# A change to a kernel

A Trainium2 kernel in raw Bass. Each change is traced through the code before it is run; then its result is given, and at the end why.

## The inputs

From the reference program:

~~~python
D_MODEL = 1024
BATCH = 1
SEQ = 512
DEPTH = 2
RG_WIDTH = 1024
RG_BLOCKS = 16
RG_BLOCK_DIM = RG_WIDTH // RG_BLOCKS
CONV_WIDTH = 4
RG_C = 8.0
SB_HEADS = 8
SB_HEAD_DIM = 64
SB_WIDTH = SB_HEADS * SB_HEAD_DIM
FOX_HEADS = 8
FOX_HEAD_DIM = 64
FOX_WIDTH = FOX_HEADS * FOX_HEAD_DIM
N_BRANCHES = 3
D_FF = 2816
Q_BLOCK = 128
N_SUBLAYERS = 3
EPS = 1e-6
IN_SIZES = (RG_WIDTH, RG_WIDTH, 3 * SB_WIDTH, 3 * FOX_WIDTH, FOX_HEADS, N_BRANCHES * D_MODEL)
N_IN = sum(IN_SIZES)
kernel_name = "hybrid_rglru_stickbreak_fox_macaron_adaln"
_drawn_inputs = setup_inputs
def setup_inputs(seed: int = 0) -> dict:
    key = jax.random.key(seed)
    ks = jax.random.split(key, 32)
    f32 = jnp.float32
    L, D = DEPTH, D_MODEL
    def nrm(k, shape, fan_in, mult=1.0):
        return jax.random.normal(k, shape, f32) * (mult * fan_in ** -0.5)
    def gain(k, shape):
        return 1.0 + 0.01 * jax.random.normal(k, shape, f32)
    def small(k, shape):
        return 0.01 * jax.random.normal(k, shape, f32)
    a_c = jax.random.uniform(ks[12], (L, RG_WIDTH), f32, 0.9, 0.999)
    a = a_c ** (1.0 / RG_C)
    rg_lam = jnp.log(a) - jnp.log1p(-a)
    return {
        "x": jax.random.normal(ks[0], (BATCH, SEQ, D), f32),
        "c": jax.random.normal(ks[1], (BATCH, D), f32),
        "ffn1_norm": gain(ks[2], (L, D)),
        "ffn1_w1": nrm(ks[3], (L, D, D_FF), D),
        "ffn1_w3": nrm(ks[4], (L, D, D_FF), D),
        "ffn1_w2": nrm(ks[5], (L, D_FF, D), D_FF),
        "mix_norm": gain(ks[6], (L, D)),
        "w_in": nrm(ks[7], (L, D, N_IN), D),
        "conv_w": nrm(ks[8], (L, CONV_WIDTH, RG_WIDTH), CONV_WIDTH),
        "conv_b": small(ks[9], (L, RG_WIDTH)),
        "rg_wa": nrm(ks[10], (L, RG_BLOCKS, RG_BLOCK_DIM, RG_BLOCK_DIM), RG_BLOCK_DIM),
        "rg_ba": small(ks[11], (L, RG_WIDTH)),
        "rg_wx": nrm(ks[13], (L, RG_BLOCKS, RG_BLOCK_DIM, RG_BLOCK_DIM), RG_BLOCK_DIM),
        "rg_bx": small(ks[14], (L, RG_WIDTH)),
        "rg_lam": rg_lam,
        "fox_bf": jax.random.uniform(ks[15], (L, FOX_HEADS), f32, 2.0, 5.0),
        "merge_b": small(ks[16], (L, N_BRANCHES * D)),
        "w_rg": nrm(ks[17], (L, RG_WIDTH, D), RG_WIDTH),
        "w_sb": nrm(ks[18], (L, SB_WIDTH, D), SB_WIDTH),
        "w_fox": nrm(ks[19], (L, FOX_WIDTH, D), FOX_WIDTH),
        "w_o": nrm(ks[20], (L, D, D), D),
        "ffn2_norm": gain(ks[21], (L, D)),
        "ffn2_w1": nrm(ks[22], (L, D, D_FF), D),
        "ffn2_w3": nrm(ks[23], (L, D, D_FF), D),
        "ffn2_w2": nrm(ks[24], (L, D_FF, D), D_FF),
        "ada_w": nrm(ks[25], (L, D, N_SUBLAYERS * 3 * D), D, 0.1),
        "ada_b": small(ks[26], (L, N_SUBLAYERS * 3 * D)),
        "final_norm": gain(ks[27], (D,)),
        "final_ada_w": nrm(ks[28], (D, 2 * D), D, 0.1),
        "final_ada_b": small(ks[29], (2 * D,)),
    }
def setup_inputs(seed=0):
    import zlib
    import numpy as np
    out = dict(_drawn_inputs(seed))
    spreads = {}
    factors = {'ffn1_norm': 8.0,
     'mix_norm': 7.141,
     'rg_ba': 40.046,
     'rg_bx': 32.16,
     'merge_b': 25.251,
     'ffn2_norm': 27.759,
     'final_norm': 39.027,
     'final_ada_b': 4.052,
     'conv_b': 5.665}
    for name, (base, spread) in spreads.items():
        noise = np.random.default_rng([zlib.crc32(name.encode()), seed]).standard_normal(out[name].shape)
        drawn = base * np.exp(spread * noise) if base else spread * noise
        out[name] = __import__('jax').numpy.asarray(drawn.astype(out[name].dtype))
    for name, factor in factors.items():
        out[name] = (out[name] * factor).astype(out[name].dtype)
    return out
~~~

## The kernel

This version passes the check below. Parts that the changes do not touch are left out, as marked.

~~~python
from contextlib import ExitStack
import concourse.bass as bass
from concourse import mybir
F32 = mybir.dt.float32
F32R = mybir.dt.float32r
ALU = mybir.AluOpType
ACT = mybir.ActivationFunctionType
AX = mybir.AxisListType
P = 128
D = 1024
T = 512
DEPTH = 2
DFF = 2816
KD = D // P
KF = DFF // P
UB = 8
# ... lines 17 to 21 left out
HALF = (slice(0, T // 2), slice(T // 2, T))
NEG = -(2.0 ** 100)
FFN_UNITS = 2 * KF + KF * KD // UB
U_FFN = (0, FFN_UNITS + 88)
# ... lines 26 to 30 left out
UNITS = 2 * FFN_UNITS + 88
AHEAD = 3
RAW, RING = 2, 4
# ... lines 34 to 64 left out
V_CONVW = 96
V_CONVB, V_BA, V_BX, V_LAM = 128, 136, 144, 152
V_MERGEB = 160
# ... lines 68 to 89 left out
    def __init__(self, sem, per_layer, before=0):
        self.sem, self.per_layer, self.before = sem, per_layer, before
    def at(self, l, k):
        count = l * self.per_layer + (k + self.before)
        assert count > 0
        return count
def trunk(nc, w_units, ada_w, vecs, wf_in, wab, c_rows, x_in, out):
    with ExitStack() as ctx:
        def sb(name, shape, dt=F32):
            return ctx.enter_context(nc.sbuf_tensor(name, shape, dt))
        def sig(name, per_layer=0, before=0):
            return Signal(ctx.enter_context(nc.semaphore(name)), per_layer, before)
        x = sb("x", [P, KD, T])
        h_hi = sb("h_hi", [P, KD, T], F32R)
        h_lo = sb("h_lo", [P, KD, T], F32R)
        raw = [sb(f"raw{i}", [P, UB, P]) for i in range(RAW)]
        w_base = nc.sbuf_base
        w_hi = [sb(f"w_hi{i}", [P, UB, P], F32R) for i in range(RING)]
        w_lo = [sb(f"w_lo{i}", [P, UB, P], F32R) for i in range(RING)]
# ... lines 109 to 117 left out
        mod = sb("mod", [P, 72])
        nscale = sb("nscale", [P, 3, KD])
        gatec = sb("gatec", [P, KD])
# ... lines 121 to 135 left out
        def at(name, offset, shape, dt=F32):
            size = 4
            for s in shape[1:]:
                size *= s
            assert offset + size <= ARENA, (name, offset + size)
            return nc.alloc_sbuf_tensor_at(name, shape, dt, offset=base + offset)
# ... lines 142 to 144 left out
        tmp = [at(f"tmp{i}", 98304 + 2048 * i, [P, T]) for i in range(4)]
# ... lines 146 to 159 left out
        part = at("part", 49152, [P, KD, T])
# ... lines 161 to 189 left out
        bank = [ctx.enter_context(nc.psum_tensor(f"bank{i}", [P, T], F32))[:, :] for i in range(4)]
        bank45 = ctx.enter_context(nc.psum_tensor("bank45", [P, 2 * T], F32))
# ... lines 192 to 200 left out
        raw_loaded = [sig(f"raw_loaded{i}", 16 * UNITS // RAW, -16) for i in range(RAW)]
# ... lines 202 to 210 left out
        unit_hi = sig("unit_hi", UNITS)
        unit_lo = sig("unit_lo", UNITS)
        unit_done = sig("unit_done", UNITS)
        ada_done = sig("ada_done", 72, 16)
        mod_set = sig("mod_set", 3)
        nscale_set = sig("nscale_set", 3)
        gate_set = sig("gate_set", 3)
        x_ready = sig("x_ready", 28)
        sq_ready = sig("sq_ready", 28)
        sqsum_ready = sig("sqsum_ready", 25)
        half_done = sig("half_done", 4)
        sumsq = sig("sumsq", 6)
# ... lines 223 to 229 stand in the diff
        g_ready = sig("g_ready", 2 * KF)
        gh_ready = sig("gh_ready", 2 * KF)
        gl_ready = sig("gl_ready", 2 * KF)
# ... lines 233 to 314 left out
        def _(sp):
            def load_unit(l, u):
# ... lines 317 to 319 left out
                sp.dma_start(raw[u % RAW][:, :, :], w_units[l * UNITS + u]).then_inc(raw_loaded[u % RAW].sem, 16)
# ... lines 321 to 369 left out
        def _(gp):
# ... lines 371 to 385 left out
            def lo(l, u):
                gp.wait_ge(unit_hi.sem, unit_hi.at(l, u + 1))
                s = u % RING
                nc.gpsimd.tensor_tensor(w_lo[s][:, :, :], raw[u % RAW][:, :, :], w_hi[s][:, :, :].bitcast(F32),
                                        ALU.subtract).then_inc(unit_lo.sem, 1)
            def wab_lo_part(l, c):
                gp.wait_ge(wabh.sem, wabh.at(l, c + 1))
                nc.gpsimd.tensor_tensor(wab_lo[c % 2][:, :, :], wab_raw[:, c, :, :],
                                        wab_hi[c % 2][:, :, :].bitcast(F32), ALU.subtract).then_inc(wabl.sem, 1)
            def first_lo(u):
# ... lines 396 to 398 left out
                nc.gpsimd.tensor_tensor(dst[:, :, :], src[:, :, :], hi[:, :, :].bitcast(F32),
                                        ALU.subtract).then_inc(unit_lo.sem, 1)
            def first_xr(k):
                if k >= 2:
                    gp.wait_ge(hf_0.sem, k - 1)
                nc.gpsimd.tensor_tensor(tmp[k % 2][:, :], x[:, k, :], rstd[:, :], ALU.mult).then_inc(xr_0.sem, 1)
# ... lines 405 to 424 left out
        def _(act):
            A = nc.scalar.activation
            def tick(l, u):
                n = u + AHEAD
                if l * UNITS + n >= DEPTH * UNITS:
                    return
                if l == 0 and n in EXTRA:
                    return
                slot = n % RAW
                act.wait_ge(raw_loaded[slot].sem, raw_loaded[slot].at(l, 16 * (n // RAW + 1)))
                act.wait_ge(unit_done.sem, unit_done.at(l, n - RING + 1))
                A(w_hi[n % RING][:, :, :], raw[slot][:, :, :], ACT.Copy).then_inc(unit_hi.sem, 1)
# ... lines 437 to 447 left out
            def first_h(k):
                shift, scale = mod[:, k:k + 1], nscale[:, 0, k:k + 1]
                act.wait_ge(ada_done.sem, G0 * k + 2)
                A(shift, shift, ACT.Identity, bias=vec[:, V_ADAB + k:V_ADAB + k + 1]).then_inc(mod_0.sem, 1)
                A(scale, mod[:, KD + k:KD + k + 1], ACT.Identity, bias=spc[:, 5, k:k + 1],
                  scale=vec[:, V_NORM1 + k:V_NORM1 + k + 1]).then_inc(mod_0.sem, 1)
# ... lines 454 to 457 left out
                A(h_hi[:, k, :], tmp[k % 2][:, :], ACT.Identity, bias=shift, scale=scale).then_inc(hh_0.sem, 1)
                if k >= 2:
                    act.wait_ge(hl_0.sem, k - 1)
                A(bank[6 + k % 2][:, :], tmp[k % 2][:, :], ACT.Identity, bias=shift, scale=scale).then_inc(hf_0.sem, 1)
            def square(l, m, n, h=None):
                cols = slice(0, T) if h is None else HALF[h]
                if m >= 0:
                    act.wait_ge(x_ready.sem, x_ready.at(l, X_AT(m, n, h)))
                if n >= 3:
                    act.wait_ge(sqsum_ready.sem, sqsum_ready.at(l, SQ_BASE[m] + n - 2))
                dst = sqsum if n == 0 else bank[RS] if n == KD - 1 and h == 0 else tmp[n % 2]
                A(dst[:, cols], x[:, n, cols], ACT.Square).then_inc(sq_ready.sem, 1)
            def norm(l, m, h):
                act.wait_ge(sumsq.sem, sumsq.at(l, 2 * m + h + 1))
                A(rstd[:, HALF[h]], bank[BS][:, HALF[h]], ACT.Ln, bias=eps_col[:, 0:1], scale=1.0 / D)\
                    .then_inc(ln_ready.sem, 1)
                act.wait_ge(ln_ready.sem, ln_ready.at(l, 2 * m + h + 1))
                A(bank[RS][:, HALF[h]], rstd[:, HALF[h]], ACT.Exp, scale=-0.5).then_inc(rstd_ready.sem, 1)
            def h_round(l, m, group, h, between={}):
                act.wait_ge(nscale_set.sem, nscale_set.at(l, m + 1))
# ... lines 478 to 490 stand in the diff
                u0 = U_FFN[s]
                for f in range(KF):
                    if f:
                        tick(l, u0 + 2 * f)
                    tick(l, u0 + 2 * f + 1)
# ... lines 496 to 500 left out
                    A(tmp[f % 2][:, :], bank[2 * (f % 2)][:, :], ACT.Silu).then_inc(silu_ready.sem, 1)
                tick(l, u0 + 2 * KF)
                g_round(l, s, KF - 1)
                u = 2 * KF + 1
                for n in range(KD - 1):
                    while u < 2 * KF + ((n + 1) * KF + UB - 1) // UB:
                        tick(l, u0 + u)
                        u += 1
                    square(l, 2 * s, n)
                nc.scalar.preload_act_table_set("natural_log_exp_and_others")
                square(l, 2 * s, KD - 1, 0)
                norm(l, 2 * s, 0)
                tick(l, u0 + FFN_UNITS - 2)
            def g_round(l, s, f):
                act.wait_ge(g_ready.sem, g_ready.at(l, s * KF + f + 1))
                A(g_hi[:, f, :], tmp[2 + f % 2][:, :], ACT.Copy).then_inc(gh_ready.sem, 1)
            def rg_1(l, c):
# ... lines 518 to 523 left out
                A(xa[c % 2][:, :], bank[2 * (c % 2)][:, :], ACT.Identity, bias=vec[:, V_CONVB + c:V_CONVB + c + 1],
                  scale=vec[:, V_CONVW + 24 + c:V_CONVW + 25 + c]).then_inc(xa0_ready.sem, 1)
# ... lines 526 to 535 left out
            def rg_2(l, c0, nxt):
# ... lines 537 to 539 left out
                for c in both:
                    s, b = c % 2, 4 + 2 * (c % 2)
                    act.wait_ge(unit_done.sem, unit_done.at(l, U_GATE0(c) + 1))
                    A(part[:, c, :], bank[2 * s + 1][:, :], ACT.Sigmoid,
                      bias=vec[:, V_MERGEB + c:V_MERGEB + c + 1]).then_inc(sg0_ready.sem, 1)
# ... lines 545 to 552 left out
                for c in both:
# ... lines 554 to 558 left out
                    A(gt[c % 2][:, :], gr[c % 2][:, :], ACT.Tanh, scale=pos_sp[:, c:c + 1]).then_inc(t_ready.sem, 1)
                nc.scalar.preload_act_table_set("natural_log_exp_and_others")
                for c in both:
                    act.wait_ge(t_ready.sem, t_ready.at(l, c + 1))
                    A(gr[c % 2][:, :], gr[c % 2][:, :], ACT.Exp, scale=neg_sp[:, c:c + 1]).then_inc(a_ready.sem, 1)
                if c0 == 0:
# ... lines 565 to 567 left out
                    A(fx_b[:, :], fx_b[:, :], ACT.Exp, scale=-1.0).then_inc(fx_act.sem, 1)
                    act.wait_ge(fx_act.sem, fx_act.at(l, 2))
                    A(fx_b[:, :], fx_b[:, :], ACT.Ln, bias=one_col[0:HEADS, 0:1]).then_inc(fx_act.sem, 1)
# ... lines 571 to 575 left out
            def q_round(l, p):
# ... lines 577 to 582 left out
                A(q_hi[:, :], bank[QKV_BANK(p, 0)][:, :], ACT.Copy, scale=HD ** -0.5).then_inc(qh.sem, 1)
# ... lines 584 to 607 left out
            def sb_1(l, p, e):
# ... lines 609 to 618 left out
                A(e_f[e][:, :], e_f[e][:, :], ACT.Exp, scale=-1.0).then_inc(exp_ready.sem, 1)
                act.wait_ge(exp_ready.sem, exp_ready.at(l, n + 1))
                for part in PART:
                    A(e_f[e][:, part], e_f[e][:, part], ACT.Ln, bias=one_col[:, 0:1]).then_inc(lnp_ready.sem, 1)
# ... lines 623 to 627 left out
            def fx_1(l, p, e):
                n = 2 * (p - 4) + e
                act.wait_ge(max_ready.sem, max_ready.at(l, TT * n + TT))
                for i in range(TT):
                    b, o = FX_AT[i]
                    A(e_f[e][:, 512 * b + o:512 * b + o + P * (i + 1)], bank[ZB[e][b]][:, o:o + P * (i + 1)], ACT.Exp,
                      bias=negmax[:, e, i:i + 1], accum_out=psums[:, e, i:i + 1]).then_inc(p_ready.sem, 1)
# ... lines 635 to 652 left out
            def gate(l, kind, n):
# ... lines 654 to 659 left out
                A((sg1 if kind == GATE1 else sg2)[n % 4][:, :], bank[GATE_BANK(kind, n)][:, :], ACT.Sigmoid,
                  bias=vec[:, col:col + 1]).then_inc(sg_ready.sem, 1)
# ... lines 662 to 664 left out
            def merge(l, n):
                tick(l, U_T(COMB, n))
                act.wait_ge(mx_step.sem, mx_step.at(l, 4 * n + 4))
                A(mx_hi[:, n, :], part[:, n, :], ACT.Copy).then_inc(mxh.sem, 1)
# ... lines 669 to 674 left out
            for n in range(KD):
# ... lines 676 to 679 left out
                A((tmp[n % 2] if n else sqsum)[:, :], x[:, n, :], ACT.Square).then_inc(sq_0.sem, 1)
# ... lines 681 to 684 left out
            A(rstd[:, :], bank[BS][:, :], ACT.Ln, bias=eps_col[:, 0:1], scale=1.0 / D).then_inc(ln_0.sem, 1)
            act.wait_ge(ln_0.sem, 1)
            A(rstd[:, :], rstd[:, :], ACT.Exp, scale=-0.5).then_inc(rstd_0.sem, 1)
# ... lines 688 to 693 left out
                             (nones_r[:, :], cst[0][:, 0:128]), (mask_sb[:, :], cst[1][:, 128:256]),
                             (mask_fx[:, :], cst[1][:, 256:384]), (pick[:, :], ident[:, 0:HEADS])):
                A(dst, src, ACT.Copy).then_inc(consts_v.sem, 1)
            act.wait_ge(consts_v.sem, 6)
# ... lines 698 to 711 stand in the diff
                act.wait_ge(wf_zero.sem, 1)
                A(wf_hi, wf_raw[:, :, :], ACT.Copy).then_inc(wfh.sem, 1)
                act.wait_ge(sp_step.sem, sp_step.at(l, 1))
                A(spc[:, 1, :], spc[:, 0, :], ACT.Exp).then_inc(sp_exp.sem, 1)
# ... lines 716 to 723 left out
                for p in range(4):
                    tick(l, U_WRG(2 * p))
# ... lines 726 to 761 left out
                for n in range(KD - 1):
                    tick(l, U_WO + n)
                    if n % 2 == 1:
                        square(l, 1, n - 1)
                        square(l, 1, n)
                nc.scalar.preload_act_table_set("natural_log_exp_and_others")
                square(l, 1, KD - 2, 0)
                square(l, 1, KD - 1, 0)
                norm(l, 1, 0)
                tick(l, U_WO + KD - 1)
# ... lines 772 to 778 stand in the diff
                ffn(l, 1)
            act.wait_ge(nscale_set.sem, nscale_set.at(DEPTH, 0))
            for h in range(2):
                if h:
                    norm(DEPTH, -1, 1)
                for k in range(KD):
                    act.wait_ge(xr_ready.sem, xr_ready.at(DEPTH, 8 * h + k + 1))
                    t = fin[k // 2][:, k % 2, HALF[h]]
                    A(t, t, ACT.Identity, bias=mod[:, k:k + 1], scale=nscale[:, 0, k:k + 1]).then_inc(fin_ready.sem, 1)
                if h == 0:
                    square(DEPTH - 1, 2, KD - 1, 1)
        @block.vector
        def _(dve):
            V = nc.vector
            def ada_tile(l, a):
                col = (a + 16) % 72
                dve.wait_ge(ada_loaded[a % 2].sem, ada_loaded[a % 2].at(l, 16 * (a // 2 + 1)))
                V.tensor_tensor_reduce(ada[a % 2][:, :], ada[a % 2][:, :], c_act[:, :], 1.0, 0.0, ALU.mult, ALU.add,
                                       mod[:, col:col + 1]).then_inc(ada_done.sem, 1)
            def mod_bias(l, a1, c0, c1):
                dve.wait_ge(ada_done.sem, ada_done.at(l, a1))
                V.tensor_tensor(mod[:, c0:c1], mod[:, c0:c1], vec[:, V_ADAB + c0:V_ADAB + c1],
                                ALU.add).then_inc(mod_set.sem, 1)
            def scale_col(l, k, vnorm, group):
                dve.wait_ge(mod_set.sem, mod_set.at(l, k))
                V.scalar_tensor_tensor(out=nscale[:, group, :], in0=mod[:, 24 * group + 8:24 * group + 16], scalar=1.0,
                                       in1=vec[:, vnorm:vnorm + 8], op0=ALU.add,
                                       op1=ALU.mult).then_inc(nscale_set.sem, 1)
            def gate_col(l, s, group, half):
                V.tensor_scalar(gatec[:, :], mod[:, 24 * group + 16:24 * group + 24], 1.0, half, ALU.add,
                                ALU.mult).then_inc(gate_set.sem, 1)
                dve.wait_ge(gate_set.sem, gate_set.at(l, s + 1))
            def square_add(l, m, n, h=None):
                if n == 0:
                    return
                cols = slice(0, T) if h is None else HALF[h]
                done = SQ_BASE[m] + X_AT(m, n, h) - X_BASE[m] - 1
                dve.wait_ge(sq_ready.sem, sq_ready.at(l, X_AT(m, n, h)))
                if n > 1:
                    dve.wait_ge(sqsum_ready.sem, sqsum_ready.at(l, done - 1))
# ... lines 819 to 836 stand in the diff
                        between[k]()
                rest(KD - 1)
            def x_add(bnk, n, cols=slice(0, T)):
                V.scalar_tensor_tensor(out=x[:, n, cols], in0=bnk[:, cols], scalar=gatec[:, n:n + 1], in1=x[:, n, cols],
                                       op0=ALU.mult, op1=ALU.add).then_inc(x_ready.sem, 1)
            def ffn(l, s):
                u0 = U_FFN[s]
                tiles = (lambda u: [u] if u < 56 else []) if s == 0 else (
                    lambda u: [56 + u - 6] if 6 <= u < 22 else [])
                def gl(f):
                    dve.wait_ge(gh_ready.sem, gh_ready.at(l, s * KF + f + 1))
                    V.tensor_tensor(g_lo[:, f, :], tmp[2 + f % 2][:, :], g_hi[:, f, :].bitcast(F32),
                                    ALU.subtract).then_inc(gl_ready.sem, 1)
                for f in range(KF):
# ... lines 851 to 856 left out
                    V.tensor_tensor(tmp[2 + f % 2][:, :], tmp[f % 2][:, :], bank[2 * (f % 2) + 1][:, :],
                                    ALU.mult).then_inc(g_ready.sem, 1)
# ... lines 859 to 888 left out
            def last_half(l, s):
                dve.wait_ge(unit_done.sem, unit_done.at(l, U_FFN[s] + FFN_UNITS))
                x_add(bank[7], KD - 1, HALF[1])
            def rg_1(l, c):
                s = c % 2
                dve.wait_ge(xa0_ready.sem, xa0_ready.at(l, c + 1))
                for j in range(3):
                    if j:
                        dve.wait_ge(conv.sem, conv.at(l, 3 * c + j))
                    V.scalar_tensor_tensor(out=xa[s][:, 3 - j:T], in0=bank[2 * s][:, 0:T - 3 + j],
                                           scalar=vec[:, V_CONVW + 8 * j + c:V_CONVW + 8 * j + c + 1],
                                           in1=xa[s][:, 3 - j:T], op0=ALU.mult, op1=ALU.add).then_inc(conv.sem, 1)
# ... lines 901 to 905 left out
                V.tensor_tensor(xa_lo[s][:, :], xa[s][:, :], xa_hi[s][:, :].bitcast(F32),
                                ALU.subtract).then_inc(xal.sem, 1)
            def rg_2(l, c0):
# ... lines 909 to 913 left out
                for c in both:
                    s = c % 2
                    dve.wait_ge(a_ready.sem, a_ready.at(l, c + 1))
                    V.tensor_tensor(asq[s][:, :], gr[s][:, :], gr[s][:, :], ALU.mult).then_inc(asq_ready.sem, 1)
                    dve.wait_ge(asq_ready.sem, asq_ready.at(l, c + 1))
                    V.scalar_tensor_tensor(out=gt[s][:, :], in0=asq[s][:, :], scalar=1.0, in1=gt[s][:, :], op0=ALU.add,
                                           op1=ALU.mult).then_inc(s_ready.sem, 1)
                def recur(c):
# ... lines 922 to 924 left out
                    V.tensor_tensor(gi[s][:, :], gt[s][:, :], gi[s][:, :], ALU.mult).then_inc(u_ready.sem, 1)
# ... lines 926 to 930 left out
                    V.tensor_tensor(gel[g][:, :], gel[g][:, :], gt[s][:, :], ALU.mult).then_inc(ya_ready.sem, 1)
# ... lines 932 to 934 left out
                    V.tensor_tensor(ya_lo[:, c, :], gel[g][:, :], ya_hi[:, c, :].bitcast(F32),
                                    ALU.subtract).then_inc(yal.sem, 1)
# ... lines 937 to 944 left out
            def softplus_lambda(l):
# ... lines 946 to 966 left out
                V.scalar_tensor_tensor(out=spc[:, 0, :], in0=spc[:, 4, :], scalar=2.0, in1=spc[:, 5, :],
                                       op0=ALU.mult, op1=ALU.add).then_inc(sp_exp.sem, 1)
                dve.wait_ge(sp_exp.sem, sp_exp.at(l, 2))
                V.tensor_scalar(neg_sp[:, :], spc[:, 0, :], -8.0, None, ALU.mult).then_inc(sp_set.sem, 1)
                V.tensor_scalar(pos_sp[:, :], spc[:, 0, :], 8.0, None, ALU.mult).then_inc(sp_set.sem, 1)
# ... lines 972 to 978 left out
            def forget_2(l):
                dve.wait_ge(fx_act.sem, fx_act.at(l, 1))
                V.memset(decay[:, :].bitcast(F32), 0.0).then_inc(nch.sem, 1)
                V.tensor_scalar(fx_a[:, :], fx_a[:, :], -1.0, 0.0, ALU.mult, ALU.max).then_inc(fx_step.sem, 1)
# ... lines 983 to 990 left out
                V.tensor_tensor(decay[QUAD:QUAD + HEADS, :], fx_c[:, :], decay[0:HEADS, :].bitcast(F32),
                                ALU.subtract).then_inc(ncl.sem, 1)
            def q_rest(l, p):
                dve.wait_ge(qh.sem, qh.at(l, p + 1))
                V.scalar_tensor_tensor(out=q_lo[:, :], in0=bank[QKV_BANK(p, 0)][:, :], scalar=HD ** -0.5,
                                       in1=q_hi[:, :].bitcast(F32), op0=ALU.mult,
                                       op1=ALU.subtract).then_inc(ql.sem, 1)
            def k_rest(l, p):
                dve.wait_ge(kh.sem, kh.at(l, p + 1))
                V.tensor_tensor(k_lo[:, :], bank[QKV_BANK(p, 1)][:, :], k_hi[:, :].bitcast(F32),
                                ALU.subtract).then_inc(kl.sem, 1)
# ... lines 1002 to 1011 left out
            def sb_softplus(l, p, e):
                n = 2 * p + e
                for h, part in enumerate(PART):
                    dve.wait_ge(lnp_ready.sem, lnp_ready.at(l, 2 * n + h + 1))
                    for c in ((1, 2), (0,))[h]:
                        o, w = CHUNK[c]
                        V.scalar_tensor_tensor(out=e_f[e][:, o:o + w], in0=bank[ZB[e][c]][:, 0:w], scalar=0.0,
                                               in1=e_f[e][:, o:o + w], op0=ALU.max,
                                               op1=ALU.add).then_inc(softplus.sem, 1)
                    done = 7 * n + (2, 5)[h]
                    dve.wait_ge(softplus.sem, softplus.at(l, done))
                    V.tensor_copy(e_hi[e][:, part], e_f[e][:, part]).then_inc(softplus.sem, 1)
                    dve.wait_ge(softplus.sem, softplus.at(l, done + 1))
                    V.tensor_tensor(e_lo[e][:, part], e_f[e][:, part], e_hi[e][:, part].bitcast(F32),
                                    ALU.subtract).then_inc(softplus.sem, 1)
            def sb_split(l, p, e):
# ... lines 1028 to 1031 left out
                V.tensor_tensor(e_lo[e][:, :], e_f[e][:, :], e_hi[e][:, :].bitcast(F32),
                                ALU.subtract).then_inc(el.sem, 1)
# ... lines 1034 to 1041 left out
            def fx_norm(l, p, e):
# ... lines 1043 to 1046 left out
                for i in range(TT):
                    b, o = FX_AT[i]
                    t = e_f[e][:, 512 * b + o:512 * b + o + P * (i + 1)]
                    V.tensor_scalar(t, t, rsums[:, e, i:i + 1], None, ALU.mult).then_inc(pn_ready.sem, 1)
            def fx_split(l, p, e):
                n = 2 * (p - 4) + e
                dve.wait_ge(ph.sem, ph.at(l, 3 * n + 3))
                for c, (o, w) in enumerate(CHUNK):
                    V.tensor_tensor(e_lo[e][:, o:o + w], bank[ZB[e][c]][:, 0:w], e_hi[e][:, o:o + w].bitcast(F32),
                                    ALU.subtract).then_inc(pl.sem, 1)
            def y_rest(l, p):
                dve.wait_ge(ybh.sem, ybh.at(l, p + 1))
                hi, lo = (ys_hi, ys_lo) if p < 4 else (yf_hi, yf_lo)
                V.tensor_tensor(lo[:, p % 4, :], bank[7][:, :], hi[:, p % 4, :].bitcast(F32),
                                ALU.subtract).then_inc(ybl.sem, 1)
            def first_part(l, n):
# ... lines 1063 to 1065 left out
                V.tensor_tensor(part[:, n, :], part[:, n, :], bank[7][:, :], ALU.mult).then_inc(part_ready.sem, 1)
            def merge(l, n):
# ... lines 1068 to 1072 left out
                for g in range(2):
                    V.tensor_tensor(sg[g][:, :], sg[g][:, :], bank[4 + 2 * (n % 2) + g][:, :],
                                    ALU.mult).then_inc(mx_step.sem, 1)
                for g in range(2):
                    dve.wait_ge(mx_step.sem, mx_step.at(l, 4 * n + (1, 3)[g]))
                    V.tensor_tensor(part[:, n, :], part[:, n, :], sg[g][:, :], ALU.add).then_inc(mx_step.sem, 1)
                dve.wait_ge(mxh.sem, mxh.at(l, n + 1))
                V.tensor_tensor(mx_lo[:, n, :], part[:, n, :], mx_hi[:, n, :].bitcast(F32),
                                ALU.subtract).then_inc(mxl.sem, 1)
# ... lines 1082 to 1084 left out
            def first_ada(k):
                dve.wait_ge(ada0_loaded[k].sem, 16)
                for i in range(G0):
                    V.tensor_tensor_reduce(ada0[k][:, i, :], ada0[k][:, i, :], bank45[:, :], 1.0, 0.0, ALU.mult,
                                           ALU.add, mod[:, KD * i + k:KD * i + k + 1]).then_inc(ada_done.sem, 1)
            def first_rest(k):
                dve.wait_ge(hf_0.sem, k + 1)
                V.tensor_tensor(h_lo[:, k, :], bank[6 + k % 2][:, :], h_hi[:, k, :].bitcast(F32),
                                ALU.subtract).then_inc(hl_0.sem, 1)
            for n in range(1, KD):
# ... lines 1095 to 1097 left out
                V.tensor_tensor(sqsum[:, :], sqsum[:, :], tmp[n % 2][:, :], ALU.add).then_inc(sqsum_0.sem, 1)
            dve.wait_ge(vec_loaded.sem, 16)
            V.scalar_tensor_tensor(out=spc[:, 5, :], in0=vec[:, V_ADAB + KD:V_ADAB + 2 * KD], scalar=1.0,
                                   in1=vec[:, V_NORM1:V_NORM1 + KD], op0=ALU.add, op1=ALU.mult).then_inc(gb_0.sem, 1)
            dve.wait_ge(silu_c.sem, 1)
            dve.wait_ge(c_wide.sem, 1)
            first_ada(0)
            for k in range(1, KD):
                first_ada(k)
                first_rest(k - 1)
# ... lines 1108 to 1118 stand in the diff
                                ALU.subtract).then_inc(wfl.sem, 1)
                softplus_lambda(l)
                rg_1(l, 0)
                rg_1(l, 1)
# ... lines 1123 to 1155 left out
                for n in range(KD - 2):
                    dve.wait_ge(unit_done.sem, unit_done.at(l, U_WO + n + 1))
                    x_add(bank[n % 4], n)
                    square_add(l, 1, n)
                for n in (KD - 2, KD - 1):
                    dve.wait_ge(half_done.sem, half_done.at(l, n - KD + 4))
                    x_add(bank[WO_LAST[0][n - KD + 2]], n, HALF[0])
                    square_add(l, 1, n, 0)
                def second_adds():
                    dve.wait_ge(unit_done.sem, unit_done.at(l, U_WO + KD))
                    for n in (KD - 2, KD - 1):
                        x_add(bank[WO_LAST[1][n - KD + 2]], n, HALF[1])
# ... lines 1168 to 1175 stand in the diff
                for k in range(KD):
                    V.tensor_tensor(fin[k // 2][:, k % 2, HALF[h]], x[:, k, HALF[h]], bank[RS][:, HALF[h]],
                                    ALU.mult).then_inc(xr_ready.sem, 1)
                if h == 0:
                    last_half(DEPTH - 1, 1)
                    square_add(DEPTH - 1, 2, KD - 1, 1)
        @block.tensor
        def _(pe):
            def mm3(o, wh, wl, xh, xl, start, stop):
                nc.tensor.matmul(o, wh, xh, start=start, stop=False, skip_group_check=True)
                nc.tensor.matmul(o, wh, xl, start=False, stop=False, skip_group_check=True)
                return nc.tensor.matmul(o, wl, xh, start=False, stop=stop, skip_group_check=True)
            def unit(l, u, bnk, hi, lo):
                s = u % RING
                pe.wait_ge(unit_lo.sem, unit_lo.at(l, u + 1))
                for k in range(KD):
                    i = mm3(bnk, w_hi[s][:, k, :], w_lo[s][:, k, :], hi[:, k, :], lo[:, k, :], k == 0, k == KD - 1)
                i.then_inc(unit_done.sem, 1)
            def pair(l, u, b0, b1, hi, lo, ready=None):
# ... lines 1195 to 1197 left out
                else:
                    tiles = [(w_hi[(u + j) % RING], w_lo[(u + j) % RING]) for j in range(2)]
                for k in range(KD):
                    if ready:
                        pe.wait_ge(ready.sem, ready.at(l, k + 1))
                    for (wh, wl), b in zip(tiles, (b0, b1)):
                        i = mm3(bank[b][:, :], wh[:, k, :], wl[:, k, :], hi[:, k, :], lo[:, k, :], k == 0,
                                k == KD - 1)
# ... lines 1206 to 1235 stand in the diff
                for k in range(KD):
                    part(1, k, (0, 1))
                    if k >= 4:
                        part(1, k - 4, (2, 3))
                for k in range(KD - 4, KD):
                    part(1, k, (2, 3))
            def sum_squares(l, m, h):
# ... lines 1243 to 1245 left out
                nc.tensor.matmul(bank[BS][:, HALF[h]], ones_r[:, :].bitcast(F32), sqsum[:, HALF[h]], start=h == 0,
                                 stop=True, skip_group_check=True).then_inc(sumsq.sem, 1)
            def first_h(k, js):
                if js[0] == 0:
                    pe.wait_ge(hh_0.sem, k + 1)
                for j in js:
                    for w in (w_hi, w_lo):
                        if k == 0:
                            pe.wait_ge((unit_hi if w is w_hi else unit_lo).sem, j + 1)
                        nc.tensor.matmul(bank[j][:, :], w[j][:, k, :], h_hi[:, k, :], start=k == 0 and w is w_hi,
# ... lines 1256 to 1263 left out
            def ffn(l, s):
# ... lines 1265 to 1284 left out
                for b in range((KD - 1) * KF):
# ... lines 1286 to 1293 left out
                    sl = (2 * KF + u0 + u) % RING
# ... lines 1295 to 1301 left out
                for h in range(2):
                    for k in range(KF):
# ... lines 1304 to 1308 left out
                        sl = (2 * KF + u0 + u) % RING
# ... lines 1310 to 1326 left out
            def scores(l, p):
# ... lines 1328 to 1356 left out
                def add(dst, left, right):
# ... lines 1358 to 1457 left out
            for l in range(DEPTH):
# ... lines 1459 to 1518 left out
                for kind, n in TAIL[2:]:
# ... lines 1520 to 1534 left out
                    for j in range(KD):
                        hi, lo = (ys_hi, ys_lo) if j < 4 else (yf_hi, yf_lo)
                        i = mm3(bank[4 + 2 * (n % 2) + j // 4][:, :], w_hi[s][:, j, :], w_lo[s][:, j, :],
# ... lines 1538 to 1544 left out
                    unit(l, U_WO + n, bank[n % 4][:, :], mx_hi, mx_lo)
                pe.wait_ge(x_ready.sem, x_ready.at(l, X_AT(1, 3)))
                pe.wait_ge(unit_lo.sem, unit_lo.at(l, U_WO + KD))
                for h in range(2):
                    for n in (KD - 2, KD - 1):
                        sl = (U_WO + n) % RING
                        for k in range(KD):
                            i = mm3(bank[WO_LAST[h][n - KD + 2]][:, HALF[h]], w_hi[sl][:, k, :], w_lo[sl][:, k, :],
                                    mx_hi[:, k, HALF[h]], mx_lo[:, k, HALF[h]], k == 0, k == KD - 1)
                        i.then_inc((half_done, unit_done)[h].sem, 1)
                        if h == 1 and n == KD - 2:
                            sum_squares(l, 1, 0)
                ffn(l, 1)
            sum_squares(DEPTH, -1, 1)
ZB = [(4, 5, 6), (1, 2, 3)]
def QKV_BANK(p, j):
    return j if p == 0 else 0
def GATE_BANK(kind, n):
    if n < 2 or kind == GATE1 and n < FILL:
        return 7 if kind == GATE1 else 0
    return 2 * (n % 2) + kind - 1
RS, HF = 4, 5
WO_LAST = ((4, 5), (3, 7))
def _layout(inputs):
    import numpy as np
    g = {k: np.asarray(v, dtype=v.dtype) for k, v in inputs.items()}
    def cols(w):
        k, n = w.shape
        return w.reshape(k // P, P, n // P, P).transpose(2, 1, 0, 3)
    units = np.zeros((DEPTH * UNITS, P, UB, P), np.float32)
    for l in range(DEPTH):
        o = l * UNITS
        def ffn(u, w1, w3, w2):
            units[u:u + 2 * KF:2] = cols(w1)
            units[u + 1:u + 2 * KF:2] = cols(w3)
            d = cols(w2).transpose(0, 2, 1, 3).reshape(-1, UB, P, P)
            units[u + 2 * KF:u + FFN_UNITS] = d.transpose(0, 2, 1, 3)
        ffn(o + U_FFN[0], g["ffn1_w1"][l], g["ffn1_w3"][l], g["ffn1_w2"][l])
        ffn(o + U_FFN[1], g["ffn2_w1"][l], g["ffn2_w3"][l], g["ffn2_w2"][l])
        win = g["w_in"][l]
        a = cols(win[:, 0:2 * D])
        mg = cols(win[:, 2 * D + 3072 + HEADS:])
        rg = cols(g["w_rg"][l])
# ... lines 1588 to 1647 left out
~~~

## The check

Each version is built for the chip and then run in the instruction-level simulator with its race detector on. The run must end, and the outputs must be finite and agree with the reference within bounds. A version can fail by a data race, a semaphore race, a deadlock, NaN or inf, wrong values, a read of memory that it has not written, or a refusal by the build. The simulator fills memory that was never written with NaN and refuses most reads of bytes that still belong to an earlier tile. The race detector takes semaphore waits and drains, with what follows from them, as order. Queue order serves between TensorE's matmuls and transposes, except in the row-tile case below; on another engine it does not order a compute instruction's write after an earlier compute instruction's read, whatever the distance. It also counts as data races, when nothing orders them, two engines on one PSUM bank and 32-partition quadrant, reads included; two matmuls from different row tiles of one tiling mode into one bank and quadrant; and two Pool instructions in which different Q7 cores both read or both write the same 16 partitions, the cores being counted from each operand's start partition. A wait on an engine's compute instruction covers its earlier compute instructions. Most reads of SBUF or PSUM bytes last written under another tensor's name are refused, padding included.

## Change 1, to the kernel above

~~~diff
--- before.py
+++ after.py
@@ -223,7 +223,6 @@
         ln_ready = sig("ln_ready", 6)
         rstd_ready = sig("rstd_ready", 6)
         xr_ready = sig("xr_ready", 48, -16)
-        hf_ready = sig("hf_ready", 48, -16)
         hh_ready = sig("hh_ready", 48, -16)
         hl_ready = sig("hl_ready", 48, -16)
         silu_ready = sig("silu_ready", 2 * KF)
@@ -478,13 +477,8 @@
                 for k in range(KD):
                     j = 16 * (m + 1) + 8 * h + k
                     act.wait_ge(xr_ready.sem, xr_ready.at(l, j + 1))
-                    shift, scale = mod[:, 24 * group + k:24 * group + k + 1], nscale[:, group, k:k + 1]
-                    A(h_hi[:, k, HALF[h]], tmp[k % 2][:, HALF[h]], ACT.Identity, bias=shift,
-                      scale=scale).then_inc(hh_ready.sem, 1)
-                    if k or h:
-                        act.wait_ge(hl_ready.sem, hl_ready.at(l, j))
-                    A(bank[HF][:, HALF[h]], tmp[k % 2][:, HALF[h]], ACT.Identity, bias=shift,
-                      scale=scale).then_inc(hf_ready.sem, 1)
+                    shift = mod[:, 24 * group + k:24 * group + k + 1]
+                    A(h_hi[:, k, HALF[h]], bank[HF][:, HALF[k % 2]], ACT.Identity, bias=shift).then_inc(hh_ready.sem, 1)
                     if k in between:
                         between[k]()
             def ffn(l, s):
@@ -698,14 +692,14 @@
             A(pick[QUAD:2 * QUAD, :], ident[QUAD:2 * QUAD, QUAD:QUAD + HEADS], ACT.Copy).then_inc(consts_v.sem, 1)
             for l in range(DEPTH):
                 if l:
-                    h_round(l, -1, 0, 0, {0: lambda: tick(l - 1, UNITS - 1), 3: lambda: square(l - 1, 2, KD - 1, 1),
-                                          4: lambda: tick(l, 0)})
+                    h_round(l, -1, 0, 0, {0: lambda: tick(l - 1, UNITS - 1), 3: lambda: tick(l, 0),
+                                          4: lambda: square(l - 1, 2, KD - 1, 1)})
                     norm(l, -1, 1)
                     h_round(l, -1, 0, 1)
                 nc.scalar.preload_act_table_set("silu_and_others")
                 ffn(l, 0)
-                h_round(l, 0, 1, 0, {0: lambda: tick(l, FFN_UNITS - 1), 3: lambda: square(l, 0, KD - 1, 1),
-                                     4: lambda: tick(l, FFN_UNITS)})
+                h_round(l, 0, 1, 0, {0: lambda: tick(l, FFN_UNITS - 1), 3: lambda: tick(l, FFN_UNITS),
+                                     4: lambda: square(l, 0, KD - 1, 1)})
                 norm(l, 0, 1)
                 h_round(l, 0, 1, 1)
                 act.wait_ge(wf_loaded.sem, wf_loaded.at(l, 16))
@@ -772,7 +766,7 @@
                 def second_squares():
                     square(l, 1, KD - 2, 1)
                     square(l, 1, KD - 1, 1)
-                h_round(l, 1, 2, 0, {2: second_squares, 4: lambda: tick(l, U_FFN[1])})
+                h_round(l, 1, 2, 0, {3: second_squares, 4: lambda: tick(l, U_FFN[1])})
                 norm(l, 1, 1)
                 h_round(l, 1, 2, 1)
                 nc.scalar.preload_act_table_set("silu_and_others")
@@ -819,18 +813,22 @@
                 src = bank[RS] if n == KD - 1 and h == 0 else tmp[n % 2]
                 V.tensor_tensor(sqsum[:, cols], sqsum[:, cols], src[:, cols],
                                 ALU.add).then_inc(sqsum_ready.sem, 1)
-            def h_tiles(l, m, h, between={}):
+            def h_tiles(l, m, group, h, between={}):
                 dve.wait_ge(rstd_ready.sem, rstd_ready.at(l, 2 * m + h + 1))
+                dve.wait_ge(nscale_set.sem, nscale_set.at(l, m + 1))
                 j0 = 16 * (m + 1) + 8 * h
                 def rest(k):
-                    dve.wait_ge(hf_ready.sem, hf_ready.at(l, j0 + k + 1))
-                    V.tensor_tensor(h_lo[:, k, HALF[h]], bank[HF][:, HALF[h]],
-                                    h_hi[:, k, HALF[h]].bitcast(F32), ALU.subtract).then_inc(hl_ready.sem, 1)
+                    shift = mod[:, 24 * group + k:24 * group + k + 1]
+                    dve.wait_ge(hh_ready.sem, hh_ready.at(l, j0 + k + 1))
+                    V.scalar_tensor_tensor(out=h_lo[:, k, HALF[h]], in0=bank[HF][:, HALF[k % 2]], scalar=shift,
+                                           in1=h_hi[:, k, HALF[h]].bitcast(F32), op0=ALU.add,
+                                           op1=ALU.subtract).then_inc(hl_ready.sem, 1)
                 for k in range(KD):
                     if k >= 2:
-                        dve.wait_ge(hf_ready.sem, hf_ready.at(l, j0 + k - 1))
-                    V.tensor_tensor(tmp[k % 2][:, HALF[h]], x[:, k, HALF[h]], bank[RS][:, HALF[h]],
-                                    ALU.mult).then_inc(xr_ready.sem, 1)
+                        dve.wait_ge(hh_ready.sem, hh_ready.at(l, j0 + k - 1))
+                    V.scalar_tensor_tensor(out=bank[HF][:, HALF[k % 2]], in0=x[:, k, HALF[h]],
+                                           scalar=nscale[:, group, k:k + 1], in1=bank[RS][:, HALF[h]], op0=ALU.mult,
+                                           op1=ALU.mult).then_inc(xr_ready.sem, 1)
                     if k:
                         rest(k - 1)
                     if k in between:
@@ -1108,11 +1106,11 @@
             first_rest(KD - 1)
             for l in range(DEPTH):
                 if l:
-                    h_tiles(l, -1, 0, {3: lambda: last_half(l - 1, 1), 5: lambda: square_add(l - 1, 2, KD - 1, 1)})
-                    h_tiles(l, -1, 1)
+                    h_tiles(l, -1, 0, 0, {3: lambda: last_half(l - 1, 1), 5: lambda: square_add(l - 1, 2, KD - 1, 1)})
+                    h_tiles(l, -1, 0, 1)
                 ffn(l, 0)
-                h_tiles(l, 0, 0, {3: lambda: last_half(l, 0), 5: lambda: square_add(l, 0, KD - 1, 1)})
-                h_tiles(l, 0, 1)
+                h_tiles(l, 0, 1, 0, {3: lambda: last_half(l, 0), 5: lambda: square_add(l, 0, KD - 1, 1)})
+                h_tiles(l, 0, 1, 1)
                 gate_col(l, 1, 1, 1.0)
                 dve.wait_ge(wfh.sem, wfh.at(l, 1))
                 V.tensor_tensor(wf_lo, wf_raw[:, :, :], wf_hi.bitcast(F32),
@@ -1168,8 +1166,8 @@
                 def second_sums():
                     for n in (KD - 2, KD - 1):
                         square_add(l, 1, n, 1)
-                h_tiles(l, 1, 0, {2: second_adds, 4: second_sums})
-                h_tiles(l, 1, 1)
+                h_tiles(l, 1, 2, 0, {2: second_adds, 4: second_sums})
+                h_tiles(l, 1, 2, 1)
                 ffn(l, 1)
             for h in range(2):
                 dve.wait_ge(rstd_ready.sem, rstd_ready.at(DEPTH, -2 + h + 1))
@@ -1206,30 +1204,37 @@
                         if k == KD - 1:
                             i.then_inc(unit_done.sem, 1)
             def after_norm(l, u, m):
-                def part(h, k, js):
-                    e = 16 * (m + 1) + 8 * h + k + 1
+                def high(h, k, js):
                     if js[0] == 0:
-                        pe.wait_ge(hh_ready.sem, hh_ready.at(l, e))
+                        pe.wait_ge(hh_ready.sem, hh_ready.at(l, 16 * (m + 1) + 8 * h + k + 1))
                     if h == 0 and k == 0:
                         pe.wait_ge(unit_lo.sem, unit_lo.at(l, u + js[-1] + 1))
                     for j in js:
                         for w in (w_hi, w_lo):
                             nc.tensor.matmul(bank[j][:, HALF[h]], w[(u + j) % RING][:, k, :], h_hi[:, k, HALF[h]],
                                              start=h == 0 and k == 0 and w is w_hi, stop=False, skip_group_check=True)
+                def low(h, k, js):
                     if js[0] == 0:
-                        pe.wait_ge(hl_ready.sem, hl_ready.at(l, e))
+                        pe.wait_ge(hl_ready.sem, hl_ready.at(l, 16 * (m + 1) + 8 * h + k + 1))
                     for j in js:
                         i = nc.tensor.matmul(bank[j][:, HALF[h]], w_hi[(u + j) % RING][:, k, :], h_lo[:, k, HALF[h]],
                                              start=False, stop=k == KD - 1, skip_group_check=True)
                         if h == 1 and k == KD - 1:
                             i.then_inc(unit_done.sem, 1)
+                def part(h, k, js):
+                    high(h, k, js)
+                    low(h, k, js)
+                lag = 2 if m == 1 else 1
                 for k in range(KD):
                     if k == KD - 1:
                         sum_squares(l, m, 1)
-                    part(0, k, (0, 1))
-                    if k >= 3:
-                        part(0, k - 3, (2,))
-                for k in range(KD - 3, KD):
+                    high(0, k, (0, 1))
+                    if k:
+                        low(0, k - 1, (0, 1))
+                    if k >= lag:
+                        part(0, k - lag, (2,))
+                low(0, KD - 1, (0, 1))
+                for k in range(KD - lag, KD):
                     part(0, k, (2,))
                 for k in range(KD):
                     part(0, k, (3,))
~~~

### Trace

1. The diff in its own order.
   - Signals: `hf_ready` is deleted.
   - ACT `h_round`: the two activations from `tmp[k % 2]` become one, reading `bank[HF][:, HALF[k % 2]]` and writing `h_hi`; the `hl_ready` wait goes with the removed one.
   - ACT callers: in three calls, `between` entries change index (`tick`, `square`, `second_squares`).
   - DVE `h_tiles`: gains `group` and a wait on `nscale_set`; the product x·nscale·rstd is written to `bank[HF][:, HALF[k % 2]]`; `rest` reads that half and adds `shift`; the waits move from `hf_ready` to `hh_ready`.
   - DVE callers pass `group`.
   - PE `after_norm`: split into `high`, `low` and `part`, with `lag` 2 or 1.

2. Removed semaphore: do the counts of its replacement fit? `hf_ready` and `hh_ready` have the same shape, `(48, -16)`. For l=0, m=0, h=0, j0 = 16. `rest(0)` waits `hh_ready.at(0, 17)` = 17−16 = 1, which is the first `h_round` activation. `rest(7)` waits for 8. With h=1, j0 = 24, so `rest(0)` waits for 9. One increment per tile remains, on `hh_ready`, so the counts agree. The printed uses of `hf_ready` are all replaced; `hf_0` is a separate signal.

3. Operand legality. The new product has `in0=x` in SBUF, `in1=bank[RS]` in PSUM, a [P,1] `scalar` in SBUF and a float32 output in PSUM. The Trainium skill's PSUM page allows a VectorE instruction one PSUM tensor input and 4-byte PSUM writes. `rest` has `in0` in `bank[HF]` and `in1=h_hi` in SBUF, again one PSUM input. The shapes are [P,256] throughout. RS = 4 and HF = 5, so the product reads one bank and writes another. Nothing illegal is visible here.

4. Values. x·nscale·rstd is formed once; ACT rounds (that + shift) into `h_hi`; DVE computes (that + shift) − `h_hi`. This is the same split as before. The `nscale_set` wait on DVE, `at(l, m + 1)`, is the count ACT waits for, and `mod_set` precedes `nscale_set` through `scale_col`. The arithmetic closes.

5. Bank 5 between DVE and ACT: can DVE write tile k+1 while ACT reads tile k? The first trips, l=0, m=0, h=0:
   - DVE k=0: no `hh_ready` wait (`if k >= 2`). It writes `bank[HF][:, 0:256]`, and `xr_ready` reaches 1.
   - ACT k=0: `act.wait_ge(xr_ready.sem, xr_ready.at(l, j + 1))` with j = 16 gives 1. It then reads `bank[HF][:, 0:256]`, and `hh_ready` reaches 1 on completion.
   - DVE k=1: still no wait, since k < 2. It writes `bank[HF][:, 256:512]`, and only afterwards does `rest(0)` wait for `hh_ready` ≥ 1.

   So between the end of DVE's tile 0 and the issue of its tile 1 there is no wait on ACT, and ACT's read of tile 0 does not wait for tile 1. The two are unordered.

6. Do the halves lie in different banks? `bank` entries are `[P, T]` float32, 512 × 4 = 2048 bytes, which is one bank per partition, and `bank45` is `[P, 2 * T]`, two banks. The lines that extend the list are left out, but `bank[HF][:, HALF[h]]` was already sliced across both halves of one 512-column tensor. Bytes 0–1023 and 1024–2047 are both inside one 2 KiB bank. All 128 partitions are used by both engines, so every quadrant coincides. The skill's PSUM page says disjoint columns of one bank and quadrant still collide, a VectorE write against a ScalarE read among the pairs. The stated check counts that as a data race. The suspicion stands.

7. A middle trip, k=4: DVE waits `hh_ready.at(l, j0 + 3)` = 3, meaning tiles 0 to 2 have been read. Its preceding `rest(2)` also needs 3. ACT's tile 3 needs `xr_ready` = 4, already given by DVE at k=3. ACT reads columns 256:512 of bank 5 while DVE writes columns 0:256 of it. The same pair appears on every trip up to k=7, where ACT may be reading tile 6. The old code had `act.wait_ge(hl_ready.sem, hl_ready.at(l, j))` before ACT touched `bank[HF]` again, and DVE wrote `tmp`, not that bank. That separation was removed.

8. A second question: does DVE's write of tile k follow its own read in `rest(k-2)` in a way that counts? `rest(0)` runs in trip 1 and reads columns 0:256; tile 2 in trip 2 overwrites them. The wait between them is `hh_ready` ≥ 1, ACT's read, which precedes `rest(0)` itself. No `hl_ready` wait stands on DVE. On VectorE the check does not take queue order as ordering a write after an earlier read, so this is a same-bytes race as well.

9. The moved `between` entries: could one deadlock? In the m=1 call, DVE runs `second_adds` at k=2 and ACT runs `second_squares` at k=3. ACT's squares need those adds, which need PE's last `U_WO` units, which do not need `hh_ready`. DVE's `second_sums` at k=4 needs ACT to reach k=3, which needs only `xr_ready` of tile 3. In the other calls ACT's `square` at 4 follows DVE's `last_half` at 3 and precedes `square_add` at 5. All of these can proceed.

10. `tick(l, FFN_UNITS)` at k=3 converts unit FFN_UNITS+3 and waits for `unit_done` of FFN_UNITS units, which PE finishes without `h_round`. The j=2 weights come from `tick(l, FFN_UNITS - 1)` at k=0, in time for `part(0, k - lag, (2,))`. No cycle appears.

11. PE order: for each bank j, `high(0, 0, …)` issues the only `start=True`, before any `low`. For j = 0 and 1 `low(0, k-1)` follows `high(0, k)`, and `low(0, KD - 1)` comes after the loop. For j=2, lag 1 runs k = 0..6 in the loop and 7 after; lag 2 runs 0..5, then 6 and 7. Each product is added once. `part(0, k - lag, (2,))` has no wait of its own, but `low(0, k-1, (0, 1))` has waited for `hl_ready` of tile k−1 ≥ k−lag. That closes.

12. Weighing. Legality, counts, values and progress hold. The bank 5 overlap of DVE's write of tile 1 with ACT's read of tile 0 has no ordering on any schedule, and the unguarded overwrite after `rest(k-2)` adds a second race of the same class. The first occurrence is expected at the mixing norm of layer 0, reported as a data race on the PSUM bank.

Verdict before the run: it fails with a data race (chance of passing: 3 in 100).

### Result

The version failed with a data race.

~~~text
PsumBankConflict: PSUM bank conflict (core 0): Activation READ(bank45) and the earlier DVE WRITE(bank45) both use PSUM bank 5, partitions 0-31, and nothing orders them: the earlier instruction is DVE instruction #229 and engine Activation is only synchronized with DVE instructions through #228.
Prior Instruction I-6014 : DVE TensorScalarPtr out=[dt.float32@bank45_set+768:[[1024, 128], [1, 256]]] in=[dt.float32@x_set+512:[[4096, 128], [1, 256]], dt.float32@nscale_set+9:[[24, 128], [1, 1]], dt.float32@bank45_set:[[1024, 128], [1, 256]]] op0=AluOpType.mult reverse0=False op1=AluOpType.mult reverse1=False apply_transpose=False is_tensor_scalar_addr=False is_scalar_tensor_tensor=True is_tensor_tensor_scan=False negate_second_output=False  update:S[xr_ready]++1
Current Instruction I-2733 : ACT Activation wait:S[xr_ready]>=1 out=[dt.float32r@h_hi_set:[[4096, 128], [1, 256]]] in=[dt.float32@bank45_set+512:[[1024, 128], [1, 256]], dt.float32@mod_set+24:[[72, 128], [1, 1]], 1, 0] func=ActivationFunctionType.Identity  update:S[hh_ready]++1
~~~

## Trying a fix

Step 5 found it: DVE instruction #229 is the tile 1 product (bank45_set+768, nscale_set+9), while ACT's tile 0 activation (bank45_set+512) waits only for `xr_ready` ≥ 1. Running `rest(k - 1)` before product k orders every bank 5 access, step 8's overwrite included.

~~~diff
--- before.py
+++ after.py
@@ -825,11 +825,9 @@
                                            op1=ALU.subtract).then_inc(hl_ready.sem, 1)
                 for k in range(KD):
-                    if k >= 2:
-                        dve.wait_ge(hh_ready.sem, hh_ready.at(l, j0 + k - 1))
+                    if k:
+                        rest(k - 1)
                     V.scalar_tensor_tensor(out=bank[HF][:, HALF[k % 2]], in0=x[:, k, HALF[h]],
                                            scalar=nscale[:, group, k:k + 1], in1=bank[RS][:, HALF[h]], op0=ALU.mult,
                                            op1=ALU.mult).then_inc(xr_ready.sem, 1)
-                    if k:
-                        rest(k - 1)
                     if k in between:
                         between[k]()
~~~

Product k follows ACT's read of tile k-1, and ACT's read of tile k waits for product k, which covers `rest(k - 1)`. Before product k, `hh_ready` of tile k-1 also covers `rest(k - 2)`, so the half is free. Counts stay the same. ACT raises `hh_ready` before its `between` entry, so no cycle appears. The remaining risk is a hidden conflict over bank 5 or `tmp` in left-out lines. Passing is likely. Chance of passing: 86 in 100.

The patched version passed the check.

The run confirms that the patched order passes; it was not run on a chip. The patch cures the fault: within one bank, the added order is what the accesses need. It gives up the overlap of ACT's tile k with DVE's product k+1. "Every bank 5 access" holds only for accesses in `h_tiles` and `h_round`. Another place would be products in SBUF `tmp`, guarded by `hl_ready`; no run tested that.

## Why change 1 failed

The deciding rule, from the check and the PSUM page, is that two engines on one PSUM bank and 32-partition quadrant conflict when nothing orders them, reads included. Before the change, DVE wrote `tmp`, and `hl_ready` handed bank 5 back to ACT.

A chip would be harmed when the accesses overlap: the PSUM page measured `PSUM_COLLISION` for a ScalarE read against a VectorE write; colliding reads mostly get wrong data, while a write that collides only with a read landed intact.

The trace in hindsight. Steps 5 and 6 decided it.

Step 11 is false at one point: "has no wait of its own" fails for tile 0, where `part(0, 0, (2,))` waits on `unit_lo` through `if h == 0 and k == 0`. Its tile order stays right.

Step 8's second race, DVE's tile 2 write after `rest(0)`'s read of the same columns, was not reached by the failing run. The patched version does not have it: before product 2 DVE waits for ACT's tile 1, and ACT's wait for product 1 covers `rest(0)`.

Steps 9 and 10 rest partly on left-out PE lines. The failing run stopped before settling them; the patched version ran to its end with the same `between` entries.

To carry over. When a change moves a producer's output from SBUF into PSUM and double-buffers it, check that the two buffers lie in different banks or different 32-partition quadrants, or that waits order the engines on the shared bank, since column halves of one bank still collide across engines in the same quadrant. Also check that the reuse wait covers every reader, the writing engine's own reads included.
